# Rebalancing the attention phase: head sum-of-squares moved from the Vector engine to the Scalar engine, with a new fill schedule and step order on all engines

A Trainium2 kernel in raw Bass, reviewed for correctness before it was run.

## The reference

~~~python
import math
import jax, jax.numpy as jnp
from jax import lax
import numpy as np
D_MODEL = 1024
BATCH = 1
SEQ = 256
DEPTH = 2
N_MIXERS = 2
DIFF_HEAD_DIM = 64
DIFF_HEADS = D_MODEL // (2 * DIFF_HEAD_DIM)
MOBA_HEAD_DIM = 64
MOBA_HEADS = D_MODEL // MOBA_HEAD_DIM
MOBA_BLOCK = 256
MOBA_TOPK = 3
Q_BLOCK = 128
MOBA_Q_CHUNK = 16
D_FF = 2816
N_EXPERTS = 8
TOP_K_EXPERTS = 2
D_EXPERT = 3584
NORM_EPS = 1e-6
SUBLN_EPS = 1e-5
N_DIFF_LAYERS = (DEPTH + 1) // 2
N_MOBA_LAYERS = DEPTH // 2
kernel_name = 'hybrid_diffattn_moba_moe_trunk'
def alibi_slopes(n_heads):
    return jnp.asarray(2.0 ** (-8.0 * np.arange(1, n_heads + 1) / n_heads), dtype=jnp.float32)
def rms_norm(x, g, eps=NORM_EPS):
    x32 = x.astype(jnp.float32)
    y = x32 * lax.rsqrt(jnp.mean(x32 * x32, axis=-1, keepdims=True) + eps)
    return (y * g.astype(jnp.float32)).astype(x.dtype)
def swiglu(u, w_gate, w_up, w_down):
    return (jax.nn.silu(u @ w_gate) * (u @ w_up)) @ w_down
def diff_attention(h, w_qkv, w_o, lam, subln, layer_idx):
    B, S, _ = h.shape
    H, d = DIFF_HEADS, DIFF_HEAD_DIM
    q, k, v = jnp.split(h @ w_qkv, 3, axis=-1)
    q = q.reshape(B, S, H, 2, d).transpose(0, 2, 3, 1, 4)
    k = k.reshape(B, S, H, 2, d).transpose(0, 2, 3, 1, 4)
    v = v.reshape(B, S, H, 2 * d).transpose(0, 2, 1, 3)
    lam_init = 0.8 - 0.6 * math.exp(-0.3 * layer_idx)
    l32 = lam.astype(jnp.float32)
    lam_full = jnp.exp(jnp.sum(l32[0] * l32[1])) - jnp.exp(jnp.sum(l32[2] * l32[3])) + lam_init
    slopes = alibi_slopes(H)
    key_pos = jnp.arange(S)
    scale = d ** -0.5
    def query_block(start):
        qb = lax.dynamic_slice_in_dim(q, start, Q_BLOCK, axis=3)
        s = jnp.einsum('bhiqd,bhikd->bhiqk', qb, k).astype(jnp.float32) * scale
        dist = (start + jnp.arange(Q_BLOCK))[:, None] - key_pos[None, :]
        bias = -slopes[:, None, None] * dist.astype(jnp.float32)
        s = jnp.where(dist >= 0, s + bias[None, :, None], -jnp.inf)
        p = jax.nn.softmax(s, axis=-1)
        a = p[:, :, 0] - lam_full * p[:, :, 1]
        return jnp.einsum('bhqk,bhkd->bhqd', a.astype(v.dtype), v)
    o = lax.map(query_block, jnp.arange(0, S, Q_BLOCK))
    o = o.transpose(1, 0, 3, 2, 4).reshape(B, S, H, 2 * d)
    o = rms_norm(o, subln, SUBLN_EPS) * (1.0 - lam_init)
    return o.reshape(B, S, H * 2 * d) @ w_o
def moba_attention(h, w_qkv, w_o):
    B, S, _ = h.shape
    H, d, BLK = MOBA_HEADS, MOBA_HEAD_DIM, MOBA_BLOCK
    q, k, v = jnp.split(h @ w_qkv, 3, axis=-1)
    q = q.reshape(B, S, H, d).transpose(0, 2, 1, 3)
    k = k.reshape(B, S, H, d).transpose(0, 2, 1, 3)
    v = v.reshape(B, S, H, d).transpose(0, 2, 1, 3)
    NB = -(-S // BLK)
    pad = NB * BLK - S
    k_blocks = jnp.pad(k, ((0, 0), (0, 0), (0, pad), (0, 0))).reshape(B, H, NB, BLK, d)
    v_blocks = jnp.pad(v, ((0, 0), (0, 0), (0, pad), (0, 0))).reshape(B, H, NB, BLK, d)
    k_mean = jnp.mean(k_blocks, axis=3)
    k_eff = min(MOBA_TOPK, NB)
    b_idx = jnp.arange(B)[:, None, None, None]
    h_idx = jnp.arange(H)[None, :, None, None]
    slopes = alibi_slopes(H)
    scale = d ** -0.5
    def query_chunk(start):
        qc = lax.dynamic_slice_in_dim(q, start, MOBA_Q_CHUNK, axis=2)
        t = start + jnp.arange(MOBA_Q_CHUNK)
        own = start // BLK
        gate = jnp.einsum('bhqd,bhnd->bhqn', qc, k_mean).astype(jnp.float32)
        gate = jnp.where(jnp.arange(NB) < own, gate, -jnp.inf)
        _, sel = lax.top_k(gate, k_eff)
        valid = jnp.arange(k_eff) < own
        k_sel = k_blocks[b_idx, h_idx, sel]
        v_sel = v_blocks[b_idx, h_idx, sel]
        s_sel = jnp.einsum('bhqd,bhqjsd->bhqjs', qc, k_sel).astype(jnp.float32) * scale
        pos_sel = sel[..., None] * BLK + jnp.arange(BLK)
        dist_sel = (t[:, None, None] - pos_sel).astype(jnp.float32)
        s_sel = jnp.where(valid[:, None], s_sel - slopes[None, :, None, None, None] * dist_sel, -jnp.inf)
        k_own = lax.dynamic_index_in_dim(k_blocks, own, axis=2, keepdims=False)
        v_own = lax.dynamic_index_in_dim(v_blocks, own, axis=2, keepdims=False)
        s_own = jnp.einsum('bhqd,bhsd->bhqs', qc, k_own).astype(jnp.float32) * scale
        dist_own = t[:, None] - (own * BLK + jnp.arange(BLK))[None, :]
        s_own = jnp.where(dist_own >= 0,
                          s_own - slopes[None, :, None, None] * dist_own.astype(jnp.float32),
                          -jnp.inf)
        scores = jnp.concatenate([s_sel.reshape(B, H, MOBA_Q_CHUNK, k_eff * BLK), s_own], axis=-1)
        p = jax.nn.softmax(scores, axis=-1).astype(v.dtype)
        p_sel = p[..., :k_eff * BLK].reshape(B, H, MOBA_Q_CHUNK, k_eff, BLK)
        p_own = p[..., k_eff * BLK:]
        return (jnp.einsum('bhqjs,bhqjsd->bhqd', p_sel, v_sel)
                + jnp.einsum('bhqs,bhsd->bhqd', p_own, v_own))
    o = lax.map(query_chunk, jnp.arange(0, S, MOBA_Q_CHUNK))
    o = o.transpose(1, 0, 3, 2, 4).reshape(B, S, H * d)
    return o @ w_o
def moe_swiglu(h, router, w_gate, w_up, w_down):
    B, S, D = h.shape
    tok = h.reshape(B * S, D)
    logits = (tok @ router).astype(jnp.float32)
    top_v, top_i = lax.top_k(logits, TOP_K_EXPERTS)
    w = jax.nn.softmax(top_v, axis=-1)
    gates = jnp.sum(jax.nn.one_hot(top_i, N_EXPERTS, dtype=jnp.float32) * w[..., None], axis=1)
    out = jnp.zeros_like(tok)
    for e in range(N_EXPERTS):
        out = out + gates[:, e:e + 1].astype(tok.dtype) * swiglu(tok, w_gate[e], w_up[e], w_down[e])
    return out.reshape(B, S, D)
def setup_inputs(seed: int = 0) -> dict:
    key = jax.random.key(seed)
    ks = jax.random.split(key, 18)
    D = D_MODEL
    nrm = jax.random.normal
    return {
        'x': nrm(ks[0], (BATCH, SEQ, D), jnp.float32),
        'norm_mix': 1.0 + 0.02 * nrm(ks[1], (DEPTH, D), jnp.float32),
        'norm_ffn': 1.0 + 0.02 * nrm(ks[2], (DEPTH, D), jnp.float32),
        'diff_w_qkv': nrm(ks[3], (N_DIFF_LAYERS, D, 3 * D), jnp.float32) * D ** -0.5,
        'diff_w_o': nrm(ks[4], (N_DIFF_LAYERS, D, D), jnp.float32) * D ** -0.5,
        'diff_lambda': 0.1 * nrm(ks[5], (N_DIFF_LAYERS, 4, DIFF_HEAD_DIM), jnp.float32),
        'diff_subln': 1.0 + 0.02 * nrm(ks[6], (N_DIFF_LAYERS, 2 * DIFF_HEAD_DIM), jnp.float32),
        'moba_w_qkv': nrm(ks[7], (N_MOBA_LAYERS, D, 3 * D), jnp.float32) * D ** -0.5,
        'moba_w_o': nrm(ks[8], (N_MOBA_LAYERS, D, D), jnp.float32) * D ** -0.5,
        'ffn_w_gate': nrm(ks[9], (N_DIFF_LAYERS, D, D_FF), jnp.float32) * D ** -0.5,
        'ffn_w_up': nrm(ks[10], (N_DIFF_LAYERS, D, D_FF), jnp.float32) * D ** -0.5,
        'ffn_w_down': nrm(ks[11], (N_DIFF_LAYERS, D_FF, D), jnp.float32) * D_FF ** -0.5,
        'moe_router': nrm(ks[12], (N_MOBA_LAYERS, D, N_EXPERTS), jnp.float32) * D ** -0.5,
        'moe_w_gate': nrm(ks[13], (N_MOBA_LAYERS, N_EXPERTS, D, D_EXPERT), jnp.float32) * D ** -0.5,
        'moe_w_up': nrm(ks[14], (N_MOBA_LAYERS, N_EXPERTS, D, D_EXPERT), jnp.float32) * D ** -0.5,
        'moe_w_down': nrm(ks[15], (N_MOBA_LAYERS, N_EXPERTS, D_EXPERT, D), jnp.float32) * D_EXPERT ** -0.5,
        'final_norm': 1.0 + 0.02 * nrm(ks[16], (D,), jnp.float32),
    }
def reference(x, norm_mix, norm_ffn, diff_w_qkv, diff_w_o, diff_lambda, diff_subln,
              moba_w_qkv, moba_w_o, ffn_w_gate, ffn_w_up, ffn_w_down,
              moe_router, moe_w_gate, moe_w_up, moe_w_down, final_norm):
    h = x
    for i in range(DEPTH):
        j = i // N_MIXERS
        u = rms_norm(h, norm_mix[i])
        if i % N_MIXERS == 0:
            mix = diff_attention(u, diff_w_qkv[j], diff_w_o[j], diff_lambda[j], diff_subln[j], i)
        else:
            mix = moba_attention(u, moba_w_qkv[j], moba_w_o[j])
        h = h + mix
        u = rms_norm(h, norm_ffn[i])
        if i % 2 == 0:
            ffn = swiglu(u, ffn_w_gate[j], ffn_w_up[j], ffn_w_down[j])
        else:
            ffn = moe_swiglu(u, moe_router[j], moe_w_gate[j], moe_w_up[j], moe_w_down[j])
        h = h + ffn
    return rms_norm(h, final_norm)
_drawn_inputs = setup_inputs
def setup_inputs(seed=0):
    import zlib
    import numpy as np
    out = dict(_drawn_inputs(seed))
    spreads = {}
    factors = {}
    for name, (base, spread) in spreads.items():
        noise = np.random.default_rng([zlib.crc32(name.encode()), seed]).standard_normal(out[name].shape)
        drawn = base * np.exp(spread * noise) if base else spread * noise
        out[name] = __import__('jax').numpy.asarray(drawn.astype(out[name].dtype))
    for name, factor in factors.items():
        out[name] = (out[name] * factor).astype(out[name].dtype)
    return out
~~~

## The kernel before

This version passed the check below.

Parts that the change does not touch are left out, as marked.

~~~python
import math
from contextlib import ExitStack
import numpy as np
import concourse.bass as bass
from concourse import mybir
F32 = mybir.dt.float32
F32R = mybir.dt.float32r
I32 = mybir.dt.int32
U32 = mybir.dt.uint32
ALU = mybir.AluOpType
ACT = mybir.ActivationFunctionType
AX = mybir.AxisListType
P = 128
GROUP = 512
RING = 7
HL = 6
AHEAD = 5
GS = 8
SLOT = GS * GROUP
POOL_EVERY = 4
POOL_GS = GS // POOL_EVERY
BIG = 1e30
def trunk(nc, x, norm_mix, norm_ffn, diff_w_qkv, diff_w_o, diff_lambda, diff_subln, moba_w_qkv, moba_w_o,
          ffn_w_gate, ffn_w_up, ffn_w_down, moe_router, moe_w_gate, moe_w_up, moe_w_down, final_norm, out):
    _, T, D = x.shape
    TB = T // P
    KD = D // P
    FF = ffn_w_gate.shape[2]
    E, DE = moe_w_gate.shape[1], moe_w_gate.shape[3]
    W = 512
    NF = -(-FF // W)
    NE = DE // W
    FBW = W // P
    PAIRS = D // P
    UNITS = PAIRS * TB
    EPS, SUB_EPS, SUB = 1e-6, 1e-5, 1.0 - (0.8 - 0.6 * math.exp(0.0))
    LAM_INIT = 0.8 - 0.6 * math.exp(0.0)
    SCALE = 64 ** -0.5
    assert T == 2 * P and D == 1024 and DE % W == 0 and 2 * T // (P + 1) <= 3
    slopes = [[2.0 ** (-8.0 * (p + 1) / PAIRS) for p in range(PAIRS) for _ in range(2)],
              [2.0 ** (-8.0 * (h + 1) / (2 * PAIRS)) for h in range(2 * PAIRS)]]
    slots = []
    def cols(w, k, c, n):
        return w[0].rearrange("(k p) n -> p k n", p=P)[:, :, c:c + n]
    def rows(w, r, n):
        return w[0][r:r + n, :].rearrange("(g p) n -> p g n", p=P)
    first_slot = {}
    for layer, (wqkv, wo) in enumerate(((diff_w_qkv, diff_w_o), (moba_w_qkv, moba_w_o))):
        first_slot["qkv", layer] = len(slots)
        for c in (0, D, 2 * D, W, D + W, 2 * D + W):
            slots.append((cols(wqkv, KD, c, W), GS))
        first_slot["wo", layer] = len(slots)
        for r in (0, W):
            slots.append((rows(wo, r, W), GS))
        if layer == 0:
            first_slot["ffn", 0] = len(slots)
            width = [min(W, FF - c * W) for c in range(NF)]
            gate_slot, up_slot, down_slot = {}, {}, {}
            for c in range(NF + 1):
                if c < NF:
                    gate_slot[c] = len(slots)
                    slots.append((cols(ffn_w_gate, KD, c * W, width[c]), width[c] * KD // GROUP))
                    up_slot[c] = len(slots)
                    slots.append((cols(ffn_w_up, KD, c * W, width[c]), width[c] * KD // GROUP))
                if c > 0:
                    down_slot[c - 1] = len(slots)
                    slots.append((rows(ffn_w_down, (c - 1) * W, width[c - 1]), width[c - 1] // P * D // GROUP))
    NS = len(slots)
    first_group = [sum(g for _, g in slots[:s]) for s in range(NS + 1)]
    NG = first_group[NS]
    STEPS = UNITS + 2
    FILL = ([4, 4, 3, 3, 3, 3, 3, 2, 3, 3, 1, 0, 1, 1, 1, 1, 1, 0], [4, 4, 3, 3, 3, 3, 3, 2, 3, 3, 1, 0, 1, 1, 1, 1, 1, 1])
    HALF_BUILD = 11
    filled = [[first_group[first_slot["qkv", layer] + 2] + sum(FILL[layer][:t]) for t in range(STEPS + 1)]
              for layer in range(2)]
    ends = [[[s for s in range(first_slot["qkv", layer] + 2, first_slot["wo", layer])
              if filled[layer][t] < first_group[s + 1] <= filled[layer][t + 1]] for t in range(STEPS)]
            for layer in range(2)]
    assert all(filled[layer][11] == first_group[first_slot["wo", layer]] for layer in range(2))
    group_of = [(s, g) for s in range(NS) for g in range(slots[s][1])]
    by_pool = [g % POOL_EVERY == POOL_EVERY - 1 for _, g in group_of]
    pool_upto = [sum(by_pool[:n]) for n in range(NG + 1)]
    dve_upto = [n - pool_upto[n] for n in range(NG + 1)]
    item_slots = [("gate", 0), ("up", 0)]
    for c in range(1, NE):
        item_slots += [("gate", c), ("up", c), ("down", c - 1)]
    item_slots += [("down", NE - 1)]
    item_slot = {key: j for j, key in enumerate(item_slots)}
    IS = len(item_slots)
    IG = GS * IS
    assert IS % RING == 0 and IG % HL == 0 and all(g == GS for _, g in slots[-RING:])
    with ExitStack() as ctx:
        def sb(name, shape, dt=F32, stack=ctx):
            return stack.enter_context(nc.sbuf_tensor(name, shape, dt))
        def sem(name):
            return ctx.enter_context(nc.semaphore(name))
# ... lines 97 to 101 left out
        res = sb("res", [P, TB, D])
        rowbuf = sb("rowbuf", [P, TB, D])
        rt = sb("rt", [P, KD, E])
        expert_no = sb("expert_no", [P, E])
# ... lines 106 to 167 left out
        psA = ctx.enter_context(nc.psum_tensor("psA", [P, 2, W], F32))
        psB = ctx.enter_context(nc.psum_tensor("psB", [P, 2, W], F32))
        psY = ctx.enter_context(nc.psum_tensor("psY", [P, 4, W], F32))
# ... lines 171 to 238 left out
        block = ctx.enter_context(nc.Block())
        def repeat(ap, dim, n):
            layout = [list(d) for d in ap.ap]
            return bass.AP(ap.tensor, ap.offset, layout[:dim] + [[0, n]] + layout[dim:])
# ... lines 243 to 266 left out
        BUILDS = [("norm", 0), ("attn", 0), ("norm", 1), ("norm", 2), ("attn", 1), ("norm", 3)]
        ROWS_BEFORE = [0, 2, 4, 6, None, 8]
        GAIN_ROW = (0, 2 * KD, KD, 3 * KD)
        ROWS_GAINED = 11
# ... lines 271 to 275 left out
        def _(sp):
# ... lines 277 to 319 left out
            for tb in range(TB):
                sp.wait_ge(out_rows, tb + 1)
                sp.dma_start(out[0, tb * P:(tb + 1) * P, :], rowbuf[:, tb, :]).then_inc(stored, 16)
            sp.wait_ge(stored, 16 * TB)
        @block.scalar
        def _(act):
            split = [0]
            def split_to(n):
                for m in range(split[0], min(n, NG)):
                    s, g = group_of[m]
                    if g == 0:
                        act.wait_ge(slot_full[s % RING], 16 * (s // RING + 1))
                    if m >= HL:
                        act.wait_ge(group_used, m - HL + 1)
                    nc.scalar.copy(whi[:, m % HL, :], ring_group(s, g)).then_inc(hi_done, 1)
                split[0] = max(split[0], min(n, NG))
            def square_sums(norm, arrived):
                for tb in range(TB):
                    act.wait_ge(*arrived(tb))
                    nc.scalar.activation(rowbuf[:, tb, :], res[:, tb, :], ACT.Square,
                                         accum_out=ssq[:, norm, tb:tb + 1]).then_inc(ssq_done, 1)
            def build(b, first=0, last=KD // 2):
                kind, j = BUILDS[b]
                for q in range(first, last):
                    bank = turned(b, q)
                    act.wait_ge(turn_done, 4 * b + q + 1)
                    if kind == "norm":
                        for k in range(2 * q, 2 * q + 2):
                            col = GAIN_ROW[j] + k
                            ins = nc.scalar.activation(xhi[:, k, :], bank[:, (k % 2) * T:(k % 2 + 1) * T], ACT.Copy,
                                                       scale=gain_cols[:, col:col + 1])
                    elif j == 0:
                        ins = nc.scalar.activation(xhi[:, 2 * q:2 * q + 2, :], bank, ACT.Copy,
                                                   scale=gain_cols[:, 4 * KD:4 * KD + 1])
                    else:
                        ins = nc.scalar.copy(xhi[:, 2 * q:2 * q + 2, :], bank)
                    ins.then_inc(xhi_done, 1)
            def exps(layer, u):
                n = UNITS * layer + u
                keys = (u % TB + 1) * P
                if u >= 2:
                    act.wait_ge(probT_done, n - 1)
                act.wait_ge(min_done, n + 1)
                for i in range(2):
                    ins = nc.scalar.activation(probs[:, u % 2, i, 0:keys], psY[:, u % 2, i * T:i * T + keys], ACT.Exp,
                                               scale=-1.0, bias=score_min[:, layer, u, i:i + 1],
                                               accum_out=prob_sum[:, layer, u, i:i + 1])
                ins.then_inc(exp_done, 1)
            def copy_probT(layer, u):
                n = UNITS * layer + u
                blocks = (u % TB + 1) * (1 if layer == 0 else 2)
                act.wait_ge(probT_done, n + 1)
                if u >= 2:
                    act.wait_ge(pv_done, n - 1)
                nc.scalar.copy(probsT[:, u % 2, 0:blocks, :], psY[:, 2, 0:blocks * P]).then_inc(probT_out, 1)
            def copy_out(layer, j):
                half, kind = divmod(j, 3)
                act.wait_ge(group_used, first_group[first_slot["qkv", layer] + j + 1])
                ps = psA if j % 2 == 0 else psB
                if kind == 0:
                    for b in range(4):
                        pair = 4 * half + b
                        ins = nc.scalar.activation(qT[:, pair, :], ps[:, b // 2, (b % 2) * T:(b % 2 + 1) * T],
                                                   ACT.Copy, scale=q_scale[:, layer, pair:pair + 1])
                elif kind == 1:
                    ins = nc.scalar.copy(kT[:, 4 * half:4 * half + 4, :], ps[:, :, :])
                else:
                    ins = nc.scalar.copy(val[:, :, half * W:(half + 1) * W], ps[:, :, :])
                ins.then_inc(qkv_done, 1)
            square_sums(0, lambda tb: (x_in[tb], 16))
            split_to(HL)
            act.wait_ge(gains_set, 1)
            for layer in range(2):
                if layer == 1:
                    square_sums(2, lambda tb: (res_done, TB + tb + 1))
                build(3 * layer)
                s0 = first_slot["qkv", layer]
                for j in range(2):
                    split_to(first_group[s0 + j + 1] + AHEAD)
                    copy_out(layer, j)
                if layer == 0:
                    act.wait_ge(lam_dot, 1)
                    nc.scalar.activation(small[:, 2:4], small[:, 0:2], ACT.Exp).then_inc(lam_exp, 1)
                for t in range(STEPS):
                    if t < UNITS:
                        exps(layer, t)
                    split_to(filled[layer][t] + AHEAD + FILL[layer][t] // 2)
                    if 1 <= t <= UNITS:
                        copy_probT(layer, t - 1)
                    split_to(filled[layer][t + 1] + AHEAD)
                    for s in ends[layer][t]:
                        copy_out(layer, s - s0)
                    if t == HALF_BUILD:
                        build(3 * layer + 1, 0, 2)
                split_to(first_group[first_slot["wo", layer] + 1] + AHEAD)
                build(3 * layer + 1, 2, 4)
                if layer == 1:
                    act.dma_start(gain, norm_ffn[1].partition_broadcast(P)).then_inc(gain_in, 16)
                split_to(first_group[first_slot["wo", layer] + 2] + HL)
                square_sums(2 * layer + 1, lambda tb: (res_done, 2 * TB * layer + tb + 1))
                if layer == 0:
                    build(2)
                    for c in range(NF):
                        w = width[c]
                        split_to(first_group[gate_slot[c] + 1] + AHEAD)
                        act.wait_ge(group_used, first_group[gate_slot[c] + 1])
                        nc.scalar.activation(hid[:, :, 0:w], psA[:, :, 0:w], ACT.Silu).then_inc(silu_done, 1)
                        last = down_slot[c - 1] if c else up_slot[c]
                        split_to(first_group[last + 1] + AHEAD)
                        for q in range(w // (2 * P)):
                            act.wait_ge(hidT_done, 2 * c + q + 1)
                            nc.scalar.copy(hhi[:, 2 * q:2 * q + 2, :], psB[:, q, :]).then_inc(hhi_done, 1)
                    split_to(first_group[first_slot["qkv", 1]] + HL)
            act.wait_ge(router_in, 16)
            nc.scalar.copy(rt_hi[:, :, :], rt[:, :, :]).then_inc(rt_split, 1)
            build(5)
            act.wait_ge(wdiff, 1)
            nc.scalar.activation(wtmp[:, 0, :], wtmp[:, 1, :], ACT.Exp).then_inc(wexp, 1)
            act.wait_ge(rows_done, ROWS_GAINED)
            act.wait_ge(logit_mm, 1)
            nc.scalar.copy(xhi[:, :, :].rearrange("p k t -> p (k t)"),
                           rowbuf[:, :, :].rearrange("p b d -> p (b d)")).then_inc(rowsplit, 1)
            def item_split(i, first, last):
                for m in range(first, last):
                    j, g = m // GS, m % GS
                    r = (NS + j) % RING
                    if g == 0:
                        act.wait_ge(slot_full[r], slot_landed(i, j))
                    act.wait_ge(group_used, used_at(i, m - HL + 1))
                    nc.scalar.copy(whi[:, (NG + m) % HL, :], ring[:, r, g * GROUP:(g + 1) * GROUP]).then_inc(hi_done, 1)
            def gather_hi(i):
                for q in range(2):
                    act.wait_ge(gather_mm, 2 * i + (q + 1))
                    nc.scalar.copy(ihi[:, 4 * q:4 * q + 4, :], psY[:, 2 + q, :]).then_inc(ihi_done, 1)
            def hidden_hi(i, c):
                act.wait_ge(m_hidT, i * NE + (c + 1))
                nc.scalar.copy(hhi[:, :, 0:P], psB[:, 1, :].rearrange("p (b t) -> p b t", t=P)).then_inc(m_hhi, 1)
            n = n_items(act)
            item_split(0, 0, AHEAD)
            gather_hi(0)
            with act.Fori(0, n) as i:
                done = AHEAD
                for c in range(NE):
# ... lines 463 to 465 left out
                    if c:
                        hidden_hi(i, c - 1)
                    act.wait_ge(group_used, used_at(i, stop - AHEAD))
                    nc.scalar.activation(hid[:, 0, :], psA[:, 0, :], ACT.Silu).then_inc(m_silu, 1)
                stop = GS * item_slot["down", NE - 1] + AHEAD
# ... lines 471 to 474 left out
                item_split(i + 1, 0, AHEAD)
                act.wait_ge(group_used, used_at(i, IG))
                act.wait_ge(pickT_set, 2 * i + 2)
                nc.scalar.activation(yhi[:, :], psY[:, 0:2, :].rearrange("p b n -> p (b n)"), ACT.Copy,
                                     scale=gate_of_slot[:, 0:1]).then_inc(yhi_done, 1)
            act.dma_start(gain, final_norm.partition_broadcast(P)).then_inc(gain_in, 16)
            square_sums(4, lambda tb: (add_done, n * TB + (tb + 1)))
        @block.gpsimd
        def _(pool):
# ... lines 484 to 507 left out
            halved = [0]
            def halve_to(n):
                for m in range(halved[0], min(n, NG)):
                    if by_pool[m]:
# ... lines 512 to 516 left out
            def root(norm):
                for tb in range(TB):
                    pool.wait_ge(ssq_done, TB * norm + tb + 1)
                    at = rstd[:, norm, tb:tb + 1]
                    link(nc.gpsimd.tensor_scalar(at, ssq[:, norm, tb:tb + 1], 1.0 / D, EPS, ALU.mult, ALU.add))
                    nc.gpsimd.tensor_tensor(at, at, halfneg[:, 0:1], ALU.pow).then_inc(rstd_done, 1)
            root(0)
            for half in range(2):
                if half == 0:
                    halve_to(filled[0][UNITS // 2 + 2] + AHEAD)
                else:
                    halve_to(first_group[first_slot["wo", 0] + 1] + AHEAD)
                pool.wait_ge(o_ssq, (half + 1) * UNITS // 2)
                at = head_rstd[:, half, :]
                link(nc.gpsimd.tensor_scalar(at, head_ssq[:, half, :], 1.0 / P, SUB_EPS, ALU.mult, ALU.add))
                nc.gpsimd.tensor_tensor(at, at, halfneg[:, 0:PAIRS], ALU.pow).then_inc(o_rstd, 1)
            halve_to(first_group[first_slot["ffn", 0]] + HL)
            root(1)
# ... lines 535 to 550 left out
        def _(dve):
# ... lines 552 to 556 left out
            halved = [0]
            def halve_to(n):
                for m in range(halved[0], min(n, NG)):
                    if not by_pool[m]:
# ... lines 561 to 565 left out
            def norm_diag(norm):
                for tb in range(TB):
                    dve.wait_ge(rstd_done, TB * norm + tb + 1)
                    nc.vector.tensor_scalar(rowbuf[:, tb, 0:P], ident[:, :], rstd[:, norm, tb:tb + 1], None,
                                            ALU.mult).then_inc(rows_done, 1)
            def build(b, first=0, last=KD // 2):
                kind, j = BUILDS[b]
                for q in range(first, last):
                    bank = turned(b, q)
                    dve.wait_ge(xhi_done, 4 * b + q + 1)
                    if kind == "norm":
                        for k in range(2 * q, 2 * q + 2):
                            col = GAIN_ROW[j] + k
                            ins = nc.vector.scalar_tensor_tensor(
                                out=xlo[:, k, :], in0=bank[:, (k % 2) * T:(k % 2 + 1) * T],
                                scalar=gain_cols[:, col:col + 1], in1=f(xhi[:, k, :]), op0=ALU.mult, op1=ALU.subtract)
                    else:
                        hi = f(xhi[:, 2 * q:2 * q + 2, :]).rearrange("p k t -> p (k t)")
                        lo = xlo[:, 2 * q:2 * q + 2, :].rearrange("p k t -> p (k t)")
                        if j == 0:
                            ins = nc.vector.scalar_tensor_tensor(
                                out=lo, in0=bank, scalar=gain_cols[:, 4 * KD:4 * KD + 1], in1=hi,
                                op0=ALU.mult, op1=ALU.subtract)
                        else:
                            ins = nc.vector.tensor_tensor(lo, bank, hi, ALU.subtract)
                    ins.then_inc(xlo_done, 1)
            def minima(layer, u):
                n = UNITS * layer + u
                keys = (u % TB + 1) * P
                d = dist[:, 0:P] if u % TB == 0 else dist[:, P:3 * P]
                dve.wait_ge(score_done, n + 1)
                for i in range(2):
                    s = psY[:, u % 2, i * T:i * T + keys]
                    ins = nc.vector.tensor_tensor_reduce(
                        out=s, in0=s, in1=d, scale=slopes[layer][2 * (u // TB) + i], scalar=3e38, op0=ALU.add,
                        op1=ALU.min, accum_out=score_min[:, layer, u, i:i + 1])
                ins.then_inc(min_done, 1)
            def combine(u):
                keys = (u % TB + 1) * P
                dve.wait_ge(exp_done, u + 1)
                link(nc.vector.reciprocal(prob_inv[:, 0, u, :], prob_sum[:, 0, u, :]))
                link(nc.vector.tensor_scalar(mix[:, u:u + 1], prob_sum[:, 0, u, 0:1], prob_inv[:, 0, u, 1:2],
                                             small[:, 4:5], ALU.mult, ALU.mult))
                nc.vector.scalar_tensor_tensor(
                    out=probs[:, u % 2, 0, 0:keys], in0=probs[:, u % 2, 1, 0:keys], scalar=mix[:, u:u + 1],
                    in1=probs[:, u % 2, 0, 0:keys], op0=ALU.mult, op1=ALU.add).then_inc(mixed, 1)
            def invert(u):
                dve.wait_ge(exp_done, UNITS + u + 1)
                nc.vector.reciprocal(prob_inv[:, 1, u, :], prob_sum[:, 1, u, :]).then_inc(mixed, 1)
            def output_rows(layer, u):
                pair, tb = u // TB, u % TB
                dve.wait_ge(pv_done, UNITS * layer + u + 1)
                rows_ = rowbuf[:, tb, pair * P:(pair + 1) * P]
                if layer == 0:
                    nc.vector.tensor_scalar(rows_, psY[:, 3, 0:P], prob_inv[:, 0, u, 0:1], None,
                                            ALU.mult).then_inc(o_done, 1)
                    dve.wait_ge(o_done, u + 1)
                    at = tb * (PAIRS // 2) + pair % (PAIRS // 2)
                    nc.vector.tensor_tensor_reduce(
                        out=junk[:, :], in0=rows_, in1=rows_, scale=1.0, scalar=0.0, op0=ALU.mult, op1=ALU.add,
                        accum_out=head_ssq[:, pair // (PAIRS // 2), at:at + 1]).then_inc(o_ssq, 1)
                else:
                    dve.wait_ge(mixed, UNITS + u + 1)
                    nc.vector.tensor_tensor(rows_.rearrange("p (i d) -> p i d", i=2),
                                            psY[:, 3, 0:P].rearrange("p (i d) -> p i d", i=2),
                                            repeat(prob_inv[:, 1, u, :], 2, 64), ALU.mult).then_inc(o_done, 1)
            def add_to_residual(tb, ps):
                r = res[:, tb, :]
                return nc.vector.tensor_tensor(r, ps.rearrange("p b n -> p (b n)"), r, ALU.add)
            for layer in range(2):
                for pair in range(PAIRS):
                    for i in range(2):
                        nc.vector.memset(q_scale[64 * i:64 * i + 64, layer, pair:pair + 1],
                                         -SCALE / slopes[layer][2 * pair + i])
            halve_to(HL)
            dve.wait_ge(consts, 1)
            norm_diag(0)
            dve.wait_ge(gains_T, 1)
            nc.vector.tensor_copy(gain_cols[:, 0:4 * KD], psA[:, 0, 0:4 * KD])
            nc.vector.tensor_scalar(gain_cols[:, 4 * KD:4 * KD + 1], psA[:, 0, 4 * KD:4 * KD + 1], SUB, None,
                                    ALU.mult).then_inc(gains_set, 1)
            for layer in range(2):
                build(3 * layer)
                halve_to(filled[layer][0] + AHEAD)
                if layer == 0:
                    dve.wait_ge(lam_in, 16)
                    for i in range(2):
                        ins = nc.vector.tensor_tensor_reduce(
                            out=lam_prod, in0=lam[:, 2 * i, :], in1=lam[:, 2 * i + 1, :], scale=1.0, scalar=0.0,
                            op0=ALU.mult, op1=ALU.add, accum_out=small[:, i:i + 1])
                        if i == 0:
                            link(ins)
                    ins.then_inc(lam_dot, 1)
                    dve.wait_ge(lam_exp, 1)
                    link(nc.vector.tensor_tensor(small[:, 5:6], small[:, 3:4], small[:, 2:3], ALU.subtract))
                    link(nc.vector.tensor_scalar(small[:, 4:5], small[:, 5:6], -LAM_INIT, None, ALU.add))
                for t in range(STEPS):
                    if t < UNITS:
                        minima(layer, t)
                    if 1 <= t <= UNITS:
                        if layer == 0:
                            combine(t - 1)
                        else:
                            invert(t - 1)
                    halve_to(filled[layer][t] + AHEAD + FILL[layer][t] // 2)
                    if t >= 2:
                        output_rows(layer, t - 2)
                    halve_to(filled[layer][t + 1] + AHEAD)
                    if layer == 0 and t in (UNITS // 2 + 2, STEPS - 1):
                        half = 0 if t < UNITS else 1
                        if half:
                            halve_to(first_group[first_slot["wo", 0] + 1] + AHEAD)
                        dve.wait_ge(o_rstd, half + 1)
                        for tb in range(TB):
                            rows_ = rowbuf[:, tb, half * W:(half + 1) * W].rearrange("p (h d) -> p h d", d=P)
                            factor = head_rstd[:, half, tb * (PAIRS // 2):(tb + 1) * (PAIRS // 2)]
                            ins = nc.vector.tensor_tensor(rows_, rows_, repeat(factor, 2, P), ALU.mult)
                        ins.then_inc(rows_done, 1)
                    if t == HALF_BUILD:
                        build(3 * layer + 1, 0, 2)
                halve_to(first_group[first_slot["wo", layer] + 1] + AHEAD)
                build(3 * layer + 1, 2, 4)
                end = first_group[first_slot["wo", layer] + 2]
                halve_to(end + HL)
                dve.wait_ge(group_used, end)
                for tb, ps in enumerate((psA, psB)):
                    add_to_residual(tb, ps[:, :, :]).then_inc(res_done, 1)
                if layer == 1:
                    break
                norm_diag(1)
                build(2)
                for c in range(NF):
                    w = width[c]
                    halve_to(first_group[up_slot[c] + 1] + AHEAD)
                    dve.wait_ge(silu_done, c + 1)
                    dve.wait_ge(group_used, first_group[up_slot[c] + 1])
                    nc.vector.tensor_tensor(hid[:, :, 0:w], psB[:, :, 0:w], hid[:, :, 0:w], ALU.mult).then_inc(hid_done, 1)
                    last = down_slot[c - 1] if c else up_slot[c]
                    halve_to(first_group[last + 1] + AHEAD)
                    for q in range(w // (2 * P)):
                        dve.wait_ge(hhi_done, 2 * c + q + 1)
                        nc.vector.tensor_tensor(
                            hlo[:, 2 * q:2 * q + 2, :].rearrange("p k t -> p (k t)"), psB[:, q, :],
                            f(hhi[:, 2 * q:2 * q + 2, :]).rearrange("p k t -> p (k t)"), ALU.subtract).then_inc(hlo_done, 1)
                end = first_group[first_slot["qkv", 1]]
                halve_to(end + HL)
                dve.wait_ge(group_used, end)
                for tb in range(TB):
# ... lines 714 to 717 left out
            norm_diag(3)
            build(5)
            dve.wait_ge(gain_in, 16)
            dve.wait_ge(turn_done, 4 * 6)
            for tb in range(TB):
                ins = nc.vector.scalar_tensor_tensor(out=rowbuf[:, tb, :], in0=res[:, tb, :], scalar=rstd[:, 3, tb:tb + 1],
                                                     in1=gain, op0=ALU.mult, op1=ALU.mult)
            ins.then_inc(rows_done, 1)
            dve.wait_ge(logit_mm, 1)
            link(nc.vector.tensor_copy(logit[:, :, :], psA[:, 0, 0:TB * E].rearrange("p (b e) -> p b e", e=E)))
# ... lines 728 to 736 left out
            link(ins)
            nc.vector.tensor_tensor(member[:, :, :], isA[:, :, :], isB[:, :, :], ALU.add).then_inc(member_set, 1)
            dve.wait_ge(wexp, 1)
            link(nc.vector.tensor_scalar(wtmp[:, 1, :], wtmp[:, 0, :], 1.0, None, ALU.add))
# ... lines 741 to 771 left out
            def one_hots(i):
# ... lines 773 to 787 left out
                dve.wait_ge(pick_set, 4 * i + 3)
                nc.vector.tensor_scalar(key[:, :, :], key[:, :, :], -float(P), None, ALU.add).then_inc(pick_set, 1)
                dve.wait_ge(pick_set, 4 * i + 4)
            def item_halve(i, first, last):
# ... lines 792 to 815 left out
            with dve.Fori(0, n) as i:
                done = AHEAD
                for c in range(NE):
# ... lines 819 to 827 left out
                    dve.wait_ge(m_silu, i * NE + (c + 1))
                    dve.wait_ge(group_used, used_at(i, stop - AHEAD))
                    nc.vector.tensor_tensor(hid[:, 0, :], psB[:, 0, :], hid[:, 0, :], ALU.mult).then_inc(m_hid, 1)
                    if c == 0:
                        add_scattered(i, 1)
# ... lines 833 to 850 left out
            for tb in range(TB):
                dve.wait_ge(rstd_done, TB * 4 + tb + 1)
                nc.vector.scalar_tensor_tensor(out=rowbuf[:, tb, :], in0=res[:, tb, :], scalar=rstd[:, 4, tb:tb + 1],
                                               in1=gain, op0=ALU.mult, op1=ALU.mult).then_inc(out_rows, 1)
        @block.tensor
        def _(pe):
            mm = nc.tensor.matmul
            def three(ps, xh, xl, wh, wl, start, stop, shared=False):
                mm(ps, xh, wh, start=start, stop=False, skip_group_check=shared)
                mm(ps, xh, wl, start=False, stop=False, skip_group_check=shared)
                return mm(ps, xl, wh, start=False, stop=stop, skip_group_check=shared)
            def build(b, first=0, last=KD // 2):
                kind, j = BUILDS[b]
                for q in range(first, last):
                    if b == 4:
                        pe.wait_ge(o_done, UNITS + (q // 2 + 1) * UNITS // 2)
                    elif kind == "attn":
                        pe.wait_ge(rows_done, ROWS_BEFORE[b] + q // 2 + 1)
                    for tb in range(TB):
                        if kind == "norm" and q == 0:
                            pe.wait_ge(rows_done, ROWS_BEFORE[b] + tb + 1)
                        for k in range(2):
                            at = turned(b, q)[:, k * T + tb * P:k * T + (tb + 1) * P]
# ... lines 874 to 939 left out
            def scores(layer, u):
                n, pair, tb = UNITS * layer + u, u // TB, u % TB
                keys = (tb + 1) * P
                pe.wait_ge(qkv_done, 6 * layer + (2 if pair < PAIRS // 2 else 5))
                if u >= 2:
                    pe.wait_ge(exp_done, n - 1)
# ... lines 946 to 953 left out
            def turn_probs(layer, u):
                n, tb = UNITS * layer + u, u % TB
                if layer == 0:
                    pe.wait_ge(mixed, u + 1)
                else:
                    pe.wait_ge(exp_done, n + 1)
                if u >= 1:
                    pe.wait_ge(probT_out, n)
                at = 0
                for i in range(1 if layer == 0 else 2):
                    for kb in range(tb + 1):
                        ins = nc.tensor.transpose(psY[:, 2, at * P:(at + 1) * P],
                                                  probs[:, u % 2, i, kb * P:(kb + 1) * P], ident[:, :])
                        at += 1
                ins.then_inc(probT_done, 1)
            def weigh_values(layer, u):
                n, pair, tb = UNITS * layer + u, u // TB, u % TB
                pe.wait_ge(probT_out, n + 1)
                pe.wait_ge(qkv_done, 6 * layer + (3 if pair < PAIRS // 2 else 6))
                if u >= 1:
                    pe.wait_ge(o_done, n)
                heads = 1 if layer == 0 else 2
                wide = P // heads
                for i in range(heads):
                    for kb in range(tb + 1):
                        c = pair * P + i * wide
                        ins = mm(psY[:, 3, i * wide:(i + 1) * wide], probsT[:, u % 2, i * (tb + 1) + kb, :],
                                 val[:, kb, c:c + wide], start=kb == 0, stop=kb == tb)
                ins.then_inc(pv_done, 1)
            pe.wait_ge(consts, 1)
            pe.wait_ge(gains_in, 16 * 3)
            nc.tensor.transpose(psA[:, 0, 0:4 * KD + 1], gain_rows[0:4 * KD + 1, :],
                                ident[0:4 * KD + 1, 0:4 * KD + 1]).then_inc(gains_T, 1)
            for layer in range(2):
                b = 3 * layer
                build(b)
                for j in range(2):
                    for g in range(GS):
                        qkv_group(layer, j, g)
                for t in range(STEPS):
                    start, stop = filled[layer][t], filled[layer][t + 1]
                    middle = start + FILL[layer][t] // 2
                    if t < UNITS:
                        scores(layer, t)
                    fill(layer, start, middle)
                    if 1 <= t <= UNITS:
                        turn_probs(layer, t - 1)
                    fill(layer, middle, stop)
                    if t >= 2:
                        weigh_values(layer, t - 2)
                    if t == HALF_BUILD:
                        build(b + 1, 0, 2)
                fill(layer, filled[layer][STEPS], first_group[first_slot["wo", layer] + 1])
                build(b + 1, 2, 4)
                fill(layer, first_group[first_slot["wo", layer] + 1], first_group[first_slot["wo", layer] + 2])
                if layer == 1:
                    break
                build(2)
                for c in range(NF + 1):
                    if c < NF:
                        if c:
                            pe.wait_ge(silu_done, c)
                        cols_slot(gate_slot[c], 2, psA, width[c])
                        if c:
                            pe.wait_ge(hlo_done, 2 * c)
                        cols_slot(up_slot[c], 2, psB, width[c])
                    if c:
                        def hidden_left(g, c=c):
                            pe.wait_ge(hlo_done, 2 * (c - 1) + g // 2 + 1)
                            return hhi[:, g, :], hlo[:, g, :]
                        rows_slot(down_slot[c - 1], hidden_left, (psY[:, 0:2, :], psY[:, 2:4, :]), c == 1, c == NF)
                    if c < NF:
                        pe.wait_ge(hid_done, c + 1)
                        for q in range(width[c] // (2 * P)):
# ... lines 1028 to 1032 left out
                            ins.then_inc(hidT_done, 1)
            build(5)
            pe.wait_ge(rt_split, 2)
            for tb in range(TB):
# ... lines 1037 to 1121 left out
_INS = ["x", "norm_mix", "norm_ffn", "diff_w_qkv", "diff_w_o", "diff_lambda", "diff_subln", "moba_w_qkv", "moba_w_o",
        "ffn_w_gate", "ffn_w_up", "ffn_w_down", "moe_router", "moe_w_gate", "moe_w_up", "moe_w_down", "final_norm"]
def kernel(**inputs):
# ... lines 1125 to 1128 left out
    for name in _INS:
        a = np.ascontiguousarray(inputs[name])
        arrays[f"in_{name}"] = a
        args.append(nc.dram_tensor(f"in_{name}", a.shape, mybir.dt.from_np(a.dtype), kind="ExternalInput").ap())
    args.append(nc.dram_tensor("out", inputs["x"].shape, F32, kind="ExternalOutput").ap())
# ... lines 1134 to 1136 left out
~~~

## The change

The change shortens the Vector engine's work in each attention step by computing the per-head sums of squares on the Scalar engine, as a Square activation with an accumulator output three steps behind the scores. The weight-group fill schedule is redistributed so that the qkv projections finish one step earlier, and the first half of the output-projection operand is built at step 12. Within a step, the tensor engine now weighs values before it fills, and the Vector engine combines the previous unit before taking the new minima. Head normalisation becomes a helper called once inside the step loop and once after it.

~~~diff
--- before.py
+++ after.py
@@ -68,10 +68,10 @@
     NS = len(slots)
     first_group = [sum(g for _, g in slots[:s]) for s in range(NS + 1)]
     NG = first_group[NS]
     STEPS = UNITS + 2
-    FILL = ([4, 4, 3, 3, 3, 3, 3, 2, 3, 3, 1, 0, 1, 1, 1, 1, 1, 0], [4, 4, 3, 3, 3, 3, 3, 2, 3, 3, 1, 0, 1, 1, 1, 1, 1, 1])
-    HALF_BUILD = 11
+    FILL = ([5, 3, 3, 3, 3, 3, 3, 3, 4, 2, 0, 0, 0, 1, 1, 1, 1, 1], [5, 3, 3, 3, 3, 3, 3, 3, 4, 2, 0, 0, 0, 1, 1, 1, 1, 1])
+    HALF_BUILD = 12
     filled = [[first_group[first_slot["qkv", layer] + 2] + sum(FILL[layer][:t]) for t in range(STEPS + 1)]
               for layer in range(2)]
     ends = [[[s for s in range(first_slot["qkv", layer] + 2, first_slot["wo", layer])
               if filled[layer][t] < first_group[s + 1] <= filled[layer][t + 1]] for t in range(STEPS)]
@@ -371,8 +371,14 @@
                 act.wait_ge(probT_done, n + 1)
                 if u >= 2:
                     act.wait_ge(pv_done, n - 1)
                 nc.scalar.copy(probsT[:, u % 2, 0:blocks, :], psY[:, 2, 0:blocks * P]).then_inc(probT_out, 1)
+            def head_square(u):
+                pair, tb = u // TB, u % TB
+                at = tb * (PAIRS // 2) + pair % (PAIRS // 2)
+                act.wait_ge(o_done, u + 1)
+                nc.scalar.activation(junk[:, :], rowbuf[:, tb, pair * P:(pair + 1) * P], ACT.Square,
+                                     accum_out=head_ssq[:, pair // (PAIRS // 2), at:at + 1]).then_inc(o_ssq, 1)
             def copy_out(layer, j):
                 half, kind = divmod(j, 3)
                 act.wait_ge(group_used, first_group[first_slot["qkv", layer] + j + 1])
                 ps = psA if j % 2 == 0 else psB
@@ -400,18 +406,22 @@
                 if layer == 0:
                     act.wait_ge(lam_dot, 1)
                     nc.scalar.activation(small[:, 2:4], small[:, 0:2], ACT.Exp).then_inc(lam_exp, 1)
                 for t in range(STEPS):
+                    if layer == 0 and t >= 3:
+                        head_square(t - 3)
                     if t < UNITS:
                         exps(layer, t)
+                    if t == HALF_BUILD:
+                        build(3 * layer + 1, 0, 2)
                     split_to(filled[layer][t] + AHEAD + FILL[layer][t] // 2)
                     if 1 <= t <= UNITS:
                         copy_probT(layer, t - 1)
                     split_to(filled[layer][t + 1] + AHEAD)
                     for s in ends[layer][t]:
                         copy_out(layer, s - s0)
-                    if t == HALF_BUILD:
-                        build(3 * layer + 1, 0, 2)
+                if layer == 0:
+                    head_square(UNITS - 1)
                 split_to(first_group[first_slot["wo", layer] + 1] + AHEAD)
                 build(3 * layer + 1, 2, 4)
                 if layer == 1:
                     act.dma_start(gain, norm_ffn[1].partition_broadcast(P)).then_inc(gain_in, 16)
@@ -618,18 +628,20 @@
                 rows_ = rowbuf[:, tb, pair * P:(pair + 1) * P]
                 if layer == 0:
                     nc.vector.tensor_scalar(rows_, psY[:, 3, 0:P], prob_inv[:, 0, u, 0:1], None,
                                             ALU.mult).then_inc(o_done, 1)
-                    dve.wait_ge(o_done, u + 1)
-                    at = tb * (PAIRS // 2) + pair % (PAIRS // 2)
-                    nc.vector.tensor_tensor_reduce(
-                        out=junk[:, :], in0=rows_, in1=rows_, scale=1.0, scalar=0.0, op0=ALU.mult, op1=ALU.add,
-                        accum_out=head_ssq[:, pair // (PAIRS // 2), at:at + 1]).then_inc(o_ssq, 1)
                 else:
                     dve.wait_ge(mixed, UNITS + u + 1)
                     nc.vector.tensor_tensor(rows_.rearrange("p (i d) -> p i d", i=2),
                                             psY[:, 3, 0:P].rearrange("p (i d) -> p i d", i=2),
                                             repeat(prob_inv[:, 1, u, :], 2, 64), ALU.mult).then_inc(o_done, 1)
+            def norm_heads(half):
+                dve.wait_ge(o_rstd, half + 1)
+                for tb in range(TB):
+                    rows_ = rowbuf[:, tb, half * W:(half + 1) * W].rearrange("p (h d) -> p h d", d=P)
+                    factor = head_rstd[:, half, tb * (PAIRS // 2):(tb + 1) * (PAIRS // 2)]
+                    ins = nc.vector.tensor_tensor(rows_, rows_, repeat(factor, 2, P), ALU.mult)
+                ins.then_inc(rows_done, 1)
             def add_to_residual(tb, ps):
                 r = res[:, tb, :]
                 return nc.vector.tensor_tensor(r, ps.rearrange("p b n -> p (b n)"), r, ALU.add)
             for layer in range(2):
@@ -659,31 +671,25 @@
                     dve.wait_ge(lam_exp, 1)
                     link(nc.vector.tensor_tensor(small[:, 5:6], small[:, 3:4], small[:, 2:3], ALU.subtract))
                     link(nc.vector.tensor_scalar(small[:, 4:5], small[:, 5:6], -LAM_INIT, None, ALU.add))
                 for t in range(STEPS):
-                    if t < UNITS:
-                        minima(layer, t)
                     if 1 <= t <= UNITS:
                         if layer == 0:
                             combine(t - 1)
                         else:
                             invert(t - 1)
+                    if t < UNITS:
+                        minima(layer, t)
+                    if layer == 0 and t == HALF_BUILD - 1:
+                        norm_heads(0)
+                    if t == HALF_BUILD:
+                        build(3 * layer + 1, 0, 2)
                     halve_to(filled[layer][t] + AHEAD + FILL[layer][t] // 2)
                     if t >= 2:
                         output_rows(layer, t - 2)
                     halve_to(filled[layer][t + 1] + AHEAD)
-                    if layer == 0 and t in (UNITS // 2 + 2, STEPS - 1):
-                        half = 0 if t < UNITS else 1
-                        if half:
-                            halve_to(first_group[first_slot["wo", 0] + 1] + AHEAD)
-                        dve.wait_ge(o_rstd, half + 1)
-                        for tb in range(TB):
-                            rows_ = rowbuf[:, tb, half * W:(half + 1) * W].rearrange("p (h d) -> p h d", d=P)
-                            factor = head_rstd[:, half, tb * (PAIRS // 2):(tb + 1) * (PAIRS // 2)]
-                            ins = nc.vector.tensor_tensor(rows_, rows_, repeat(factor, 2, P), ALU.mult)
-                        ins.then_inc(rows_done, 1)
-                    if t == HALF_BUILD:
-                        build(3 * layer + 1, 0, 2)
+                if layer == 0:
+                    norm_heads(1)
                 halve_to(first_group[first_slot["wo", layer] + 1] + AHEAD)
                 build(3 * layer + 1, 2, 4)
                 end = first_group[first_slot["wo", layer] + 2]
                 halve_to(end + HL)
@@ -991,19 +997,19 @@
                     for g in range(GS):
                         qkv_group(layer, j, g)
                 for t in range(STEPS):
                     start, stop = filled[layer][t], filled[layer][t + 1]
-                    middle = start + FILL[layer][t] // 2
+                    middle = stop - FILL[layer][t] // 2
                     if t < UNITS:
                         scores(layer, t)
+                    if t == HALF_BUILD:
+                        build(b + 1, 0, 2)
+                    if t >= 2:
+                        weigh_values(layer, t - 2)
                     fill(layer, start, middle)
                     if 1 <= t <= UNITS:
                         turn_probs(layer, t - 1)
                     fill(layer, middle, stop)
-                    if t >= 2:
-                        weigh_values(layer, t - 2)
-                    if t == HALF_BUILD:
-                        build(b + 1, 0, 2)
                 fill(layer, filled[layer][STEPS], first_group[first_slot["wo", layer] + 1])
                 build(b + 1, 2, 4)
                 fill(layer, first_group[first_slot["wo", layer] + 1], first_group[first_slot["wo", layer] + 2])
                 if layer == 1:
~~~

## The check

The check is the build for the chip, then a run in the instruction-level simulator with its race detector on. The run must end, and the outputs must be finite and agree with the reference within bounds. The ways it can end:

A. it passes
B. a data race: two accesses to the same memory (SBUF, PSUM or DRAM) that nothing orders, a PSUM bank conflict among them
C. a semaphore race: a wait that different increments can meet, or an increment or clear that is not ordered with a wait and can change what the wait sees
D. deadlock or hang: instructions wait on each other for ever, whether the build finds the cycle, the simulator stops, or the run times out
E. NaN or inf turns up in an output or on the way
F. wrong values: finite, but they differ from the reference by more than the check allows
G. a read of memory that was never written or still holds another tile's data, or an access out of bounds
H. the build refuses the kernel: no space, an operand or instruction that the hardware rules do not allow, or a check of the builder such as low-precision accumulation
I. the chip stops the program with an error

## The review, before the run

Constants: `UNITS`=16, `STEPS`=18, `HL`=6, `AHEAD`=5. Below, "wo" is the first output-projection group.

**Schedule.** The new `FILL` running sums are 5, 8, 11, 14, 17, 20, 23, 26, 30, 32, 32, 32, 32, then up to 37. The assertion at `filled[layer][11]` holds. Slots j=2..5 end in steps 1, 4, 7 and 9. `scores(8)` needs `qkv_done` 5 at step 8, and `weigh_values(8)` needs 6 at step 10. Both are satisfied one step ahead.

**PE order.** `weigh_values(t-2)` waits for `probT_out` from ACT step t-1 and `o_done` from DVE step t-1, so there is no cycle. With `FILL`=1, `middle` now equals `stop`, so the first wo group at step 13 precedes `turn_probs(12)`. It still follows `weigh_values(11)`, whose `o_done` wait covers `output_rows(10)`. That comes after the DVE half build of step 12, so the reads of the turned banks are ordered.

**Half build at step 12.** PE waits for `rows_done` 3, from `norm_heads(0)` at DVE step 11. That needs `o_rstd` 1, hence `o_ssq` 8, hence `head_square(7)` at ACT step 10, hence `output_rows(7)` at DVE step 9. The chain is acyclic. Layer 1 waits for `o_done` 24, reached at DVE step 9. All qkv groups are issued by step 9, so `xhi` can be overwritten.

**Tail of layer 0.** DVE stops in `norm_heads(1)` with groups halved through wo+9. Pool's last group before `o_ssq` 16 is wo+11, which ACT splits once `group_used` reaches wo+6. PE can consume through wo+7, so there is no deadlock.

**Counts.** `head_square` runs for u=0..14 in steps 3..17, then for u=15 after the loop. That gives sixteen `o_ssq` increments, matching Pool's waits of 8 and 16.

**`rowbuf`.** `norm_heads` overwrites rows that ACT read, ordered by `o_ssq` then `o_rstd`. The same chain orders DVE's own earlier writes. `head_ssq` columns are distinct, and the Square numerics match.

**`junk`: least trust.** Every `head_square` writes the whole `junk[:, :]` on ACT, with no wait on the previous write. Before, DVE wrote it, and `dve.wait_ge(o_done, u + 1)` stood before each write. The awaited `tensor_scalar` followed the previous reduce on DVE, so that wait also ordered successive scratch writes. The move loses this: ACT waits on DVE's `o_done`, which says nothing about ACT's own previous Square.

An indirect ordering through `hi_done` exists only sometimes. At step 3 DVE halves relative group 16, split after `head_square(0)`, before `output_rows(1)`. At step 4 the corresponding group is 19, which belongs to Pool (19 % 4 = 3), so that link is missing between `head_square(1)` and `head_square(2)`.

At steps 10 to 12 there are no new splits at all. Between `head_square(7)` and `head_square(8)`, ACT waits on `probT_done` 9 and 10, `min_done` 11, `pv_done` 8 and `o_done` 9. Tracing back, these depend on `exps(9)`, `copy_probT(8)` and `copy_out(5)`, all issued before `head_square(7)`. `o_ssq` is observed only by Pool. These are two writes of the same bytes with no semaphore order.

The file suggests this matters on one engine. The two `lam_prod` reduces share only their scratch output, yet the first carries `link(ins)`. A detector that does not credit engine program order will report write-after-write on `junk`. The values themselves are discarded, so no wrong output would show. One that accepts in-order writes lets the version pass. A rotating scratch, or a wait on `o_ssq` >= u before each Square, would close it.

A 0.32, B 0.57, C 0.02, D 0.04, E 0.005, F 0.02, G 0.01, H 0.01, I 0.005

Forecast: B

## The result

The version failed with a data race.

~~~text
RaceCondition: Single-core race (core 0)
WRITE(junk) without proper synchronization with prior op WRITE(junk) which is Activation instruction #65, but this WRITE is only synchronized with Activation instructions through #64.
Prior Instruction I-641 : ACT Activation wait:S[o_done]>=2 out=[dt.float32@junk_set:[[128, 128], [1, 128]], dt.float32@head_ssq_set+4:[[16, 128], [1, 1]]] in=[dt.float32@rowbuf_set+1024:[[2048, 128], [1, 128]], 0, 1, 0] func=ActivationFunctionType.Square  update:S[o_ssq]++1
Current Instruction I-661 : ACT Activation wait:S[o_done]>=3 out=[dt.float32@junk_set:[[128, 128], [1, 128]], dt.float32@head_ssq_set+1:[[16, 128], [1, 1]]] in=[dt.float32@rowbuf_set+128:[[2048, 128], [1, 128]], 0, 1, 0] func=ActivationFunctionType.Square  update:S[o_ssq]++1
~~~

## The repair

A later version passed the same check. Against the failing version:

~~~diff
--- before.py
+++ after.py
@@ -370,18 +370,20 @@
                 blocks = (u % TB + 1) * (1 if layer == 0 else 2)
                 act.wait_ge(probT_done, n + 1)
                 if u >= 2:
                     act.wait_ge(pv_done, n - 1)
                 nc.scalar.copy(probsT[:, u % 2, 0:blocks, :], psY[:, 2, 0:blocks * P]).then_inc(probT_out, 1)
             def head_square(u):
                 pair, tb = u // TB, u % TB
                 at = tb * (PAIRS // 2) + pair % (PAIRS // 2)
                 act.wait_ge(o_done, u + 1)
+                if u >= 1:
+                    act.wait_ge(o_ssq, u)
                 nc.scalar.activation(junk[:, :], rowbuf[:, tb, pair * P:(pair + 1) * P], ACT.Square,
                                      accum_out=head_ssq[:, pair // (PAIRS // 2), at:at + 1]).then_inc(o_ssq, 1)
             def copy_out(layer, j):
                 half, kind = divmod(j, 3)
                 act.wait_ge(group_used, first_group[first_slot["qkv", layer] + j + 1])
                 ps = psA if j % 2 == 0 else psB
                 if kind == 0:
                     for b in range(4):
                         pair = 4 * half + b
~~~

## Why

**The fault.** Every call of the new ACT helper writes the same scratch tile:

`nc.scalar.activation(junk[:, :], rowbuf[:, tb, pair * P:(pair + 1) * P], ACT.Square,`

Its only wait is `act.wait_ge(o_done, u + 1)`. That semaphore is incremented by DVE in `output_rows`. It orders the read of `rowbuf`, but says nothing about ACT's own previous write of `junk`.

**Which calls collided.** The prior instruction waits for `o_done` 2 and writes `head_ssq_set+4`. For u=1, pair is 0, tb is 1 and `at` is 4. The current one waits for `o_done` 3 and writes `head_ssq_set+1`. For u=2, pair is 1, tb is 0 and `at` is 1. So the pair is `head_square(1)` in step 4 and `head_square(2)` in step 5.

**Why "#65" and "through #64".** ACT's activations and copies can be counted from its code:

- Before the step loop: 2 squares, 6 splits, 8 in `build(0)`, 7 splits, 4 copies, 8 splits, 1 copy and the lambda exponential make 37.
- Steps 0 to 2 add 7, 7 and 6, which makes 57.
- Step 3 adds `head_square(0)` (58), two exponentials, the split of group 32 (61), a probability copy and the splits of groups 33 and 34 (63 and 64).
- Step 4 opens with `head_square(1)`, number 65.

DVE halves group 34 at the end of its step 3, because 34 % 4 is 2. Its halving evidently waits for the split; that loop body is left out. In step 4 the only new group before `output_rows(2)` is 35, and 35 % 4 is 3, so Pool takes it. Hence `o_done` 3 vouches for ACT up to the split of group 34 and no further.

ACT's other waits in step 4 lead back no later than step 3. `probT_done` 4, for instance, leads to `exps(3)` and `copy_probT(2)`.

The pair u=0 and u=1 escaped by luck. Group 32 is split after `head_square(0)`, and DVE halves it before `output_rows(1)`.

**Why the old code passed.** On DVE the reduce followed `dve.wait_ge(o_done, u + 1)`. The awaited `tensor_scalar` ran on the same engine after the previous reduce, so one wait covered the `rowbuf` read and the earlier `junk` write. Moving the reduce to ACT kept the wait and lost its second meaning.

**The repair.** It adds `if u >= 1:` and `act.wait_ge(o_ssq, u)`. `head_square` calls run in order, each adding one to `o_ssq`, so the value u means calls 0 to u-1 have completed. The awaited increment is always earlier on ACT, so no cycle arises. This is a real order, not a suppression.

The repair leaves the failing version's fill lists, `HALF_BUILD`, step reordering and `norm_heads` unchanged. The fill lists helped decide which pairs had an incidental order.

**Not settled.** A separate scratch per call would also fit the message, but was not run. Whether the left-out lines use `junk` elsewhere is not shown.

## On a chip

Harm is unlikely as far as the printed code goes, since nothing printed reads `junk` and the `head_ssq` columns are distinct. The Trainium skill's VectorE page measures stale same-engine reads after writes where no semaphore stands between, including for a ScalarE accumulator output. It does not cover two successive writes, so nothing shown settles what the chip would do here.

## The review in hindsight

The review was right, and the deciding step was to ask what the old wait had ordered besides the read: "The move loses this: ACT waits on DVE's `o_done`, which says nothing about ACT's own previous Square." It then traced the indirect orderings and named the exact missing link, "between `head_square(1)` and `head_square(2)`", which is the pair the tool reported.

One hesitation remained: it left open whether the detector credits engine program order, and kept 0.32 for passing. It had already cited the best printed evidence on that, the `link(ins)` between two `lam_prod` reduces that share only scratch output. That evidence suggested a requirement but did not prove it.

## What to carry to other kernels

When an instruction moves to another engine, list everything its old wait ordered, including earlier writes by the same engine. A wait on the other engine's semaphore may still guard the input and no longer guard a reused output.

A discarded output is still a write to this detector: successive writes of one scratch tile on ACT or DVE need a wait or an explicit drain between them even on one engine. An order that exists only through unrelated work can vanish at the trips where that work goes to another engine or is absent.
